# A change to a kernel

A Trainium2 kernel in raw Bass. Each change is traced through the code before it is run; then its result is given, and at the end why.

## The inputs

From the reference program:

~~~python
D_MODEL = 1024
BATCH = 1
SEQ = 256
DEPTH = 2
GRID_W = 64
RMS_EPS = 1e-6
NA_HEADS = 8
NA_HEAD_DIM = 64
NA_WIDTH = NA_HEADS * NA_HEAD_DIM
NA_KR = 8
NA_KC = 16
NA_QC = 16
NA_KCB = 2 * NA_QC
NA_NCB = GRID_W // NA_QC
FN_GROUPS = 8
FN_GROUP_DIM = 64
FN_WIDTH = FN_GROUPS * FN_GROUP_DIM
EVEN_IN = 3 * NA_WIDTH + FN_WIDTH
EVEN_MIX = NA_WIDTH + FN_WIDTH
ML_HEADS = 8
ML_QK_DIM = 64
ML_V_DIM = 128
ML_QK_WIDTH = ML_HEADS * ML_QK_DIM
ML_WIDTH = ML_HEADS * ML_V_DIM
ML_CHUNK = 64
ODD_IN = 2 * ML_QK_WIDTH + 2 * ML_WIDTH + 4 * ML_HEADS
MOE_GROUPS = 4
MOE_EXPERTS_PER_GROUP = 8
MOE_EXPERTS = MOE_GROUPS * MOE_EXPERTS_PER_GROUP
MOE_TOP_K = 2
MOE_FF = 512
MOE_BLOCK = 256
N_EVEN = (DEPTH + 1) // 2
N_ODD = DEPTH // 2
kernel_name = 'hybrid_natten_fnet_mlstm_hmoe_encoder'
_drawn_inputs = setup_inputs
def setup_inputs(seed: int = 0) -> dict:
    key = jax.random.key(seed)
    ks = jax.random.split(key, 21)
    nrm = lambda k, shape, scale: scale * jax.random.normal(k, shape, jnp.float32)
    gate_base = jnp.asarray([0.0, 3.0, 0.0, 3.0], jnp.float32)[None, :, None]
    od_gate_bias = (gate_base + nrm(ks[9], (N_ODD, 4, ML_HEADS), 0.1)).reshape(N_ODD, 4 * ML_HEADS)
    return {
        'x': nrm(ks[0], (BATCH, SEQ, D_MODEL), 1.0),
        'ev_norm': 1.0 + nrm(ks[1], (N_EVEN, D_MODEL), 0.05),
        'ev_w_in': nrm(ks[2], (N_EVEN, D_MODEL, EVEN_IN), D_MODEL ** -0.5),
        'ev_q_gain': 1.0 + nrm(ks[3], (N_EVEN, NA_HEAD_DIM), 0.05),
        'ev_k_gain': 1.0 + nrm(ks[4], (N_EVEN, NA_HEAD_DIM), 0.05),
        'ev_rel_bias': nrm(ks[5], (N_EVEN, NA_HEADS, 2 * NA_KR - 1, 2 * NA_KC - 1), 0.1),
        'ev_w_out': nrm(ks[6], (N_EVEN, EVEN_MIX, D_MODEL), EVEN_MIX ** -0.5),
        'od_norm': 1.0 + nrm(ks[7], (N_ODD, D_MODEL), 0.05),
        'od_w_in': nrm(ks[8], (N_ODD, D_MODEL, ODD_IN), D_MODEL ** -0.5),
        'od_gate_bias': od_gate_bias,
        'od_h_gain': 1.0 + nrm(ks[10], (N_ODD, ML_WIDTH), 0.05),
        'od_w_out': nrm(ks[11], (N_ODD, ML_WIDTH, D_MODEL), ML_WIDTH ** -0.5),
        'moe_norm': 1.0 + nrm(ks[12], (DEPTH, D_MODEL), 0.05),
        'moe_w_rg': nrm(ks[13], (DEPTH, D_MODEL, MOE_GROUPS), D_MODEL ** -0.5),
        'moe_b_rg': nrm(ks[14], (DEPTH, MOE_GROUPS), 0.01),
        'moe_w_re': nrm(ks[15], (DEPTH, D_MODEL, MOE_EXPERTS), D_MODEL ** -0.5),
        'moe_b_re': nrm(ks[16], (DEPTH, MOE_EXPERTS), 0.01),
        'moe_w_gate': nrm(ks[17], (DEPTH, MOE_EXPERTS, D_MODEL, MOE_FF), D_MODEL ** -0.5),
        'moe_w_up': nrm(ks[18], (DEPTH, MOE_EXPERTS, D_MODEL, MOE_FF), D_MODEL ** -0.5),
        'moe_w_down': nrm(ks[19], (DEPTH, MOE_EXPERTS, MOE_FF, D_MODEL), MOE_FF ** -0.5),
    }
def setup_inputs(seed=0):
    import zlib
    import numpy as np
    out = dict(_drawn_inputs(seed))
    spreads = {}
    factors = {}
    for name, (base, spread) in spreads.items():
        noise = np.random.default_rng([zlib.crc32(name.encode()), seed]).standard_normal(out[name].shape)
        drawn = base * np.exp(spread * noise) if base else spread * noise
        out[name] = jnp.asarray(drawn.astype(out[name].dtype))
    for name, factor in factors.items():
        out[name] = (out[name] * factor).astype(out[name].dtype)
    return out
~~~

## The kernel

This version passes the check below. Parts that the changes do not touch are left out, as marked.

~~~python
from contextlib import ExitStack
import numpy as np
import concourse.bass as bass
from concourse import mybir
P = 128
F32 = mybir.dt.float32
I32 = mybir.dt.int32
ALU = mybir.AluOpType
ACT = mybir.ActivationFunctionType
AX = mybir.AxisListType.X
ENG = mybir.EngineType
D = 1024
T = 256
TT = T // P
DC = D // P
EPS = 1e-6
GRID_W = 64
HEADS = 8
HP = HEADS // 2
NA_DH = 64
# ... lines 21 to 24 left out
ML_DV = 128
VE = ML_DV + 1
GROUPS, PER_GROUP, FF = 4, 8, 512
EXPERTS = GROUPS * PER_GROUP
ROUTE = GROUPS + EXPERTS
QUAD = 4
QUADS = EXPERTS // QUAD
CAP = P // QUAD
MAX_ROUNDS = T // CAP
DN_ROWS = FF // P
COLS = D // QUAD
SLOTS = 11
SLOT = 4096
# ... lines 38 to 44 left out
C_IDENT = 0
C_TRI = C_IDENT + P
# ... lines 47 to 58 left out
C_LAYER = max(C0_SIZE, C1_SIZE)
def shape_constants():
# ... lines 61 to 68 left out
    l0 = np.zeros((P, C_LAYER), np.float32)
# ... lines 70 to 85 left out
    l1 = np.zeros((P, C_LAYER), np.float32)
# ... lines 87 to 89 left out
    bw0 = np.where(tt[:, :P] <= s, 0.0, NEG)
    fw1 = np.where(tt[:, :P] >= s, 0.0, NEG)
    l1[:, C1_MASK:C1_SEL] = np.concatenate([fw0, bw1, bw0, fw1], axis=1)
    for h in range(HEADS):
# ... lines 94 to 100 stand in the diff
        def sb(name, width, dt=F32):
            return ctx.enter_context(nc.sbuf_tensor(name, [P, width], dt))
        def sem(name):
            return ctx.enter_context(nc.semaphore(name))
        mem = sb("mem", SLOTS * SLOT + AREA)
        x = sb("x", TT * D)
# ... lines 107 to 110 left out
        w_route = sb("w_route", 2 * DC * ROUTE)
        b_route = sb("b_route", 2 * ROUTE)
# ... lines 113 to 116 left out
        psum = ctx.enter_context(nc.psum_tensor("psum", [P, 8, 512], F32))
        def slot(n):
            return mem[:, PLACE[n] * SLOT:(PLACE[n] + 1) * SLOT]
        def carve(at, sizes):
            views, o = {}, 0
            for name, n in sizes:
                views[name] = at[:, o:o + n]
                o += n
            assert o <= at.shape[1], o
            return views
        area = mem[:, SLOTS * SLOT:SLOTS * SLOT + AREA]
        x3 = x[:, :].rearrange("p (t d) -> p t d", t=TT)
        x_in = slot(6)[:, 0:TT * D].rearrange("p (t d) -> p t d", t=TT)
# ... lines 130 to 132 left out
        def xnT_of(n):
            at = area if n % 2 else slot(4) if n == 0 else slot(3)
            return at[:, 0:DC * T].rearrange("p (c t) -> p c t", c=DC)
        ident = cst[:, C_IDENT:C_TRI]
# ... lines 137 to 141 left out
        def bank(b):
            return psum[:, b, :]
        def mbank(b):
            return psum[:, (b + 4) % 8, :]
        n_a = 4 + 2
        n_c = 6 + 2
# ... lines 148 to 154 stand in the diff
        for ph, n_loads in (("A", n_a), ("B", PIECES), ("C", n_c), ("D", PIECES)):
            for j in range(n_loads):
                if ph in RING and j // 3 == LOOP_AT:
                    continue
                n = DENSE[ph][j] if ph in DENSE else RING[ph][j % SLOTS]
                total[n] += 16
                arrived[ph, j] = (landed[n], total[n])
        def dense_slot(ph, j):
            return slot(DENSE[ph][j])
        def piece_slot(ph, n):
            return slot(RING[ph][n % SLOTS])
# ... lines 166 to 169 left out
                                  else (a["od_w_in"], a["od_w_out"], ORDER_C))
            w, b = (w_in, order[j]) if j < len(order) else (w_out, j - len(order))
            rows = "(p c) n -> p c n" if ph == "C" and j < len(order) else "(c p) n -> p c n"
            return w[0, :, b * 512:(b + 1) * 512].rearrange(rows, p=P)
# ... lines 174 to 179 stand in the diff
        s_gc = sem("gains_copied")
        s_x = sem("x_ready")
        s_xd = sem("x_dealt")
        s_ssq = sem("squares_summed")
# ... lines 184 to 199 left out
        s_qTp = {ph: sem(f"qkT_in_psum_{ph}") for ph in "AC"}
# ... lines 201 to 210 left out
        s_pT = sem("probsT_in_psum")
        s_pTc = sem("probsT_copied")
        s_pv = sem("pv_done")
        s_o = sem("attn_copied")
# ... lines 215 to 224 stand in the diff
        s_gp1 = sem("gate_exp1_ready")
        s_gln = sem("gate_log_ready")
        s_gtk = sem("gates_token_major")
        s_gTp = sem("gatesT_in_psum")
# ... lines 229 to 234 left out
        s_st = sem("st_done")
        s_bc = sem("m_broadcast")
        s_dl = sem("decay_log_ready")
        s_w = sem("decay_exp_ready")
        s_ws = sem("weighted_scores")
        s_nu = sem("num_done")
        s_rd = sem("inv_den_ready")
        s_hf = sem("h_fw_ready")
        s_hb = sem("h_ready")
# ... lines 244 to 247 left out
        s_hTp = sem("hT_in_psum")
        s_hTa = sem("hT_copied")
        A = {**carve(area, [("bias", BIAS_ROWS * HEADS * GRID_W), ("st", 160)]),
             **carve(slot(4), [("xnT", DC * T), ("sq", TT * D)]),
             **carve(slot(5), [("qkT", 8 * T), ("AB", 4 * 2 * T)]),
             **carve(slot(6), [("P", 4 * TT * T), ("PT", 4 * TT * T)]),
             **carve(slot(7), [("u", TT * 2048)]),
# ... lines 255 to 268 stand in the diff
             **carve(area[:, DC * T:DC * T + TT * D], [("L", TT * ROUTE), ("oh", 2 * TT * EXPERTS), ("mask", TT * EXPERTS),
                                                       ("G", TT * EXPERTS), ("rank", TT * EXPERTS), ("st", 64),
                                                       ("Ss", TT * P), ("Gs", TT * P), ("work", 512)])}
        SQ = {0: A["sq"], 1: area[:, DC * T:DC * T + TT * D], 2: C["og"], 3: area[:, DC * T:DC * T + TT * D]}
        u_a = A["u"].rearrange("p (t n) -> p t n", t=TT)
        qkT_a = A["qkT"].rearrange("p (c t) -> p c t", c=8)
# ... lines 275 to 277 left out
        mixT_a = A["mixT"].rearrange("p (c t) -> p c t", c=DC)
        AB = A["AB"].rearrange("p (c n) -> p c n", c=4)
        seqdft = A["lcst"][:, C0_SEQ:C0_CH].rearrange("p (t n) -> p t n", t=TT)
        chdft = A["lcst"][:, C0_CH:C0_MASK].rearrange("p (j n) -> p j n", j=2)
        namask = A["lcst"][:, C0_MASK:C0_SIZE]
        qk_c = C["qk"].rearrange("p (t n) -> p t n", t=TT)
        ve = C["ve"].rearrange("p (t h e) -> p t h e", t=TT, h=HEADS)
        og = C["og"].rearrange("p (t n) -> p t n", t=TT)
        qkT_c = C["qkT"].rearrange("p (c t) -> p c t", c=8)
        W_c = [C[f"W{h}"] for h in range(HEADS)]
        h_c = C["h"].rearrange("p (t n) -> p t n", t=TT)
        fw_c = C["fw"].rearrange("p (b t n) -> p b t n", b=2, t=TT)
        g4_c = C["g4"].rearrange("p (t j r n) -> p t j r n", t=TT, j=4, r=4)
        gtok = C["gtok"].rearrange("p (t n) -> p t n", t=TT)
        gw = C["gw"].rearrange("p (j t d h) -> p j t d h", j=3, t=TT, d=2)
        gT = C["gT"].rearrange("p (j t) -> p j t", j=4)
        F_c = C["F"].rearrange("p (d t) -> p d t", d=2)
        a_c = C["a"].rearrange("p (d t) -> p d t", d=2)
# ... lines 296 to 302 stand in the diff
        sel_c = C["lcst"][:, C1_SEL:C1_SIZE].rearrange("p (h n) -> p h n", h=HEADS)
        L3 = M["L"].rearrange("p (t n) -> p t n", t=TT)
        Ss_m = M["Ss"].rearrange("p (t e s) -> p t e s", t=TT, e=QUAD)
        Gs_m = M["Gs"].rearrange("p (t g s) -> p t g s", t=TT, g=QUAD)
        xT_m = M["xT"].rearrange("p (c s) -> p c s", c=DC)
        hT_m = M["hT"].rearrange("p (k s) -> p k s", k=DN_ROWS)
        h_m = M["h"].rearrange("p (n k) -> p k n", k=DN_ROWS)
        rk3 = M["rank"].rearrange("p (t e) -> p t e", t=TT)
        G3 = M["G"].rearrange("p (t e) -> p t e", t=TT)
# ... lines 312 to 322 left out
        def _(sp):
            sp.dma_start(ident, a["c_common"][:, C_IDENT:C_TRI]).then_inc(s_load["ident"], 16)
# ... lines 325 to 349 left out
            def last_and_more(ph, l):
                s = ms[l]
                n0 = 3 * LOOP_AT
                sp.wait_ge(used[ph], n0 + 3 - SLOTS)
                sp.wait_ge(s["rounds"], 1)
# ... lines 355 to 361 left out
            for n in range(PIECES):
                if n // 3 == LOOP_AT:
                    if n % 3 == 0:
                        last_and_more("B", 0)
                    continue
                if n < 4:
                    sp.wait_ge(used["A"], n + 1)
                elif n == 4:
                    sp.wait_ge(s_qms, 1)
                elif n == 5:
                    sp.wait_ge(s_sc, HP)
                    sp.wait_ge(s_f2, 4)
                elif n < 8:
                    sp.wait_ge(s_o, HP)
                elif n < 10:
                    sp.wait_ge(s_proj["A"], 2 if n == 8 else 4)
                elif n == 10:
                    sp.wait_ge(s_proj["A"], 4)
                else:
                    sp.wait_ge(used["B"], n - SLOTS + 1)
                expert_piece("B", 0, n)
            for j in range(n_c):
                if j < 6:
                    sp.wait_ge(used["B"], PIECES - SLOTS + 1 + j)
                elif j == 6:
                    sp.wait_ge(used["B"], PIECES)
                else:
                    sp.wait_ge(used["C"], 1)
                sp.dma_start(dense_slot("C", j).rearrange("p (c n) -> p c n", c=DC),
                             dense_source("C", j)).then_inc(arrived["C", j][0], 16)
            for n in range(PIECES):
                if n // 3 == LOOP_AT:
# ... lines 394 to 420 stand in the diff
            for g in (0, 2):
                sp.wait_ge(ms[1]["final_v"], g // 2 + 1)
                sp.dma_start(out[0].rearrange("(t p) d -> p t d", p=P)[:, :, g * COLS:(g + 1) * COLS],
# ... lines 424 to 426 left out
        def _(pool):
# ... lines 428 to 444 left out
            pool.tensor_tensor(every, every, namask.unsqueeze(1).broadcast_to([P, BIAS_ROWS * HEADS, GRID_W]),
                               ALU.add).then_inc(s_biasm, 1)
            route = w_route[:, :].rearrange("p (l c n) -> p l c n", l=2, c=DC)
            for l in range(2):
                pool.dma_start(route[:, l, :, 0:GROUPS],
                               a["moe_w_rg"][l].rearrange("(p c) n -> p c n", p=P)).then_inc(s_load["route"], 16)
                pool.dma_start(route[:, l, :, GROUPS:ROUTE],
                               a["moe_w_re"][l].rearrange("(p c) n -> p c n", p=P)).then_inc(s_load["route"], 16)
                pool.dma_start(b_route[:, l * ROUTE:l * ROUTE + GROUPS],
                               bcast(a["moe_b_rg"][l], GROUPS)).then_inc(s_load["route"], 16)
                pool.dma_start(b_route[:, l * ROUTE + GROUPS:(l + 1) * ROUTE],
                               bcast(a["moe_b_re"][l], EXPERTS)).then_inc(s_load["route"], 16)
# ... lines 457 to 464 left out
            pool.wait_ge(used["B"], PIECES)
            pool.dma_start(C["lcst"], a["c_layer1"]).then_inc(s_load["lc1"], 16)
        @block.scalar
        def _(act):
# ... lines 469 to 474 left out
            def norm(n):
# ... lines 476 to 478 left out
                for t in range(TT):
                    if n == 0:
                        act.wait_ge(s_load["x_low" if t else "x"], 16)
                    nc.scalar.activation(sq[:, t * D:(t + 1) * D], (x3 if n else x_in)[:, t], ACT.Square,
                                         accum_out=small[:, 8 + t:9 + t]).then_inc(s_ssq, 1)
                if n % 2:
                    act.wait_ge(s_load["gmoe"], 32)
                    for p in (2, 3):
                        act.wait_ge(s_xTp, 4 * n + p + 1)
                        for k in range(2):
                            c = 2 * p + k
                            nc.scalar.activation(xnT_of(n)[:, c, :], bank(p)[:, k * T:(k + 1) * T], ACT.Copy,
# ... lines 491 to 493 left out
                act.wait_ge(s_rs, n + 1)
            def inv_rms(t):
                return small[:, 14 + t:15 + t]
# ... lines 497 to 505 stand in the diff
                    for c in range(DC // 2):
                        nc.scalar.activation(xT_m[:, c], bank(6)[:, c * P:(c + 1) * P], ACT.Copy,
                                             scale=g_moe[l][:, c:c + 1]).then_inc(s["xT_a"], 1)
                def last_and_more():
                    act.wait_ge(s["rounds"], 1)
                    extra = act.value_load(extra_i[0:1, l:l + 1], min_val=0, max_val=EXPERTS * (MAX_ROUNDS - 1))
                    with act.Fori(0, extra + 1) as i:
# ... lines 513 to 517 left out
                        nc.scalar.activation(M["sg"], bank(4)[:, 0:P], ACT.Silu).then_inc(s["more_act"], 1)
                        nc.scalar.copy(M["GT"], bank(6)[:, 0:T]).then_inc(s["more_act"], 1)
                        act.wait_ge(s["more_pe"], i * 4 + 4)
                        nc.scalar.copy(M["y"], bank(5)[:, 0:COLS]).then_inc(s["more_act"], 1)
                for e in range(STATIC):
# ... lines 523 to 526 left out
                    act.wait_ge(used[ph], 3 * place(e) + 2)
                    nc.scalar.activation(M["sg"], bank(4)[:, 0:P], ACT.Silu).then_inc(s["silu"], 1)
                    act.wait_ge(s["gtp"], e + 1)
                    nc.scalar.copy(M["GT"], bank(6)[:, 0:T]).then_inc(s["gtc"], 1)
                    if e % QUAD == QUAD - 1 and e + 1 != LOOP_AT:
                        copy_chunks((e + 1) // QUAD)
                    act.wait_ge(used[ph], 3 * place(e) + 3)
                    nc.scalar.copy(M["y"], bank(5)[:, 0:COLS]).then_inc(s["y"], 1)
                act.wait_ge(s["done"], 1)
                for g in (1, 3):
                    total_g, x_g = acc_and_x(l, g)
                    nc.scalar.copy(x_g, total_g).then_inc(s["final_a"], 1)
# ... lines 539 to 543 left out
            for b in range(4):
                act.wait_ge(used["A"], b + 1)
                nc.scalar.activation(u_a[:, 0, b * 512:(b + 1) * 512], mbank(2 * b), ACT.Copy,
                                     scale=inv_rms(0)).then_inc(s_ua["A"], 1)
                if b == 0:
                    act.dma_start(A["lcst"], a["c_layer0"]).then_inc(s_load["lc0"], 16)
# ... lines 550 to 562 left out
            def copy_f1(c):
                act.wait_ge(s_f1, c + 1)
                nc.scalar.copy(AB[:, c], mbank(6 + c % 2)).then_inc(s_f1c, 1)
# ... lines 566 to 590 left out
            moe("B", 0)
            norm(2)
            def copy_u(j):
                act.wait_ge(used["C"], j + 1)
                b = ORDER_C[j]
                src = mbank(BANK_C[j])
                if b < 2:
                    nc.scalar.activation(qk_c[:, 0, b * 512:(b + 1) * 512], src, ACT.Copy,
                                         scale=inv_rms(0)).then_inc(s_ua["C"], 1)
                elif b < 4:
                    nc.scalar.activation(ve[:, 0, 4 * (b - 2):4 * (b - 1), 0:ML_DV],
                                         src.rearrange("p (h e) -> p h e", h=4), ACT.Copy,
                                         scale=inv_rms(0)).then_inc(s_ua["C"], 1)
                else:
                    for t in range(TT):
                        nc.scalar.activation(og[:, t, (b - 4) * 512:(b - 3) * 512],
                                             mbank(BANK_C[j] + t), ACT.Sigmoid, scale=inv_rms(t)).then_inc(s_og, 1)
            copy_u(0)
# ... lines 609 to 612 left out
            copy_u(1)
            def decay_exp(h):
                act.wait_ge(s_dl, h + 1)
# ... lines 616 to 618 left out
            copy_u(2)
            for h in range(HEADS):
                decay_exp(h)
            copy_u(3)
            copy_u(4)
            def forward(h):
                act.wait_ge(s_rd, h + 1)
                if h >= 2:
                    act.wait_ge(s_hb, 2 * (h - 1))
                for t in range(TT):
                    nc.scalar.activation(fw_c[:, h % 2, t], bank(0)[:, t * VE:t * VE + ML_DV], ACT.Copy,
                                         scale=C["st"][:, 4 * h + t:4 * h + t + 1]).then_inc(s_hf, 1)
# ... lines 631 to 638 stand in the diff
                nc.scalar.activation(h_stats(80, h), h_stats(80, h), ACT.Sqrt).then_inc(s_hrt, 1)
            def copy_hT(h):
                act.wait_ge(s_hTp, h + 1)
# ... lines 642 to 654 stand in the diff
                    copy_hT(h - 2)
            h_roots(HEADS - 1)
            copy_hT(HEADS - 2)
            copy_hT(HEADS - 1)
            moe("D", 1)
            for g in (1, 3):
                act.wait_ge(ms[1]["final_a"], g // 2 + 1)
# ... lines 662 to 665 left out
        def _(dve):
# ... lines 667 to 671 left out
            def link(ins):
                ins.then_inc(dvc, 1)
                join(1)
            def norm(n):
                def copy_bank(p):
                    dve.wait_ge(s_xTp, 4 * n + p + 1)
                    for k in range(2):
                        c = 2 * p + k
                        V.tensor_scalar(xnT_of(n)[:, c, :], bank(p)[:, k * T:(k + 1) * T], g_norm(n)[:, c:c + 1],
# ... lines 681 to 686 left out
                V.tensor_scalar(small[:, 10:12], small[:, 8:10], 1.0 / D, EPS, ALU.mult, ALU.add).then_inc(s_ms, 1)
# ... lines 688 to 693 left out
            def inv_rms(t):
                return small[:, 14 + t:15 + t]
            def out_proj(ph):
                q = 512 // DC
                for nb in range(2):
                    for t in range(TT):
                        dve.wait_ge(s_proj[ph], 2 * nb + t + 1)
                        dst = x3[:, t].rearrange("p (c q) -> p c q", c=DC)[:, :, nb * q:(nb + 1) * q]
                        V.tensor_tensor(dst, dst, bank(4 + 2 * nb + t).rearrange("p (q c) -> p c q", c=DC),
                                        ALU.add).then_inc(dvc, 1)
                join(4)
                dve.sem_inc(s_x, 1)
            def moe(ph, l):
                s = ms[l]
                st = M["st"]
# ... lines 709 to 717 stand in the diff
                gm = st[:, 8:10]
                link(V.reduce_max(gm, lg, AX))
                gmb = gm.unsqueeze(2).broadcast_to([P, TT, GROUPS])
                ge = st[:, 0:8].rearrange("p (t g) -> p t g", t=TT)
                V.tensor_tensor(ge, lg, gmb, ALU.subtract).then_inc(s["gsub"], 1)
                w = [M["work"][:, j * 64:(j + 1) * 64] for j in range(8)]
                w4 = [v.rearrange("p (t g e) -> p t g e", t=TT, g=GROUPS) for v in w]
                w3 = [v.rearrange("p (t e) -> p t e", t=TT) for v in w]
# ... lines 726 to 731 left out
                link(V.reduce_max(st[:, 10:12], g1, AX))
# ... lines 733 to 735 left out
                for t in range(TT):
                    le = L3[:, t, GROUPS:ROUTE].rearrange("p (g e) -> p g e", g=GROUPS)
                    V.tensor_tensor(w4[2][:, t], le, g2[:, t].unsqueeze(2).broadcast_to([P, GROUPS, PER_GROUP]),
                                    ALU.add).then_inc(dvc, 1)
                join(2)
                oh = [M["oh"][:, j * 64:(j + 1) * 64].rearrange("p (t e) -> p t e", t=TT) for j in range(2)]
                m3 = M["mask"].rearrange("p (t e) -> p t e", t=TT)
                def top(src, vmax):
                    link(V.reduce_max(vmax, src, AX))
                    for t in range(TT):
                        V.scalar_tensor_tensor(w3[4][:, t], src[:, t], vmax[:, t:t + 1], rankw,
                                               ALU.is_equal, ALU.mult).then_inc(dvc, 1)
                    join(2)
                    link(V.reduce_max(st[:, 12:14], w3[4], AX))
                def one_hot(j):
                    for t in range(TT):
                        V.tensor_scalar(oh[j][:, t], w3[4][:, t], st[:, 12 + t:13 + t], None,
                                        ALU.is_equal).then_inc(dvc, 1)
                top(w3[2], st[:, 16:18])
                one_hot(0)
                join(2)
                link(V.scalar_tensor_tensor(w3[5], oh[0], NEG, w3[2], ALU.mult, ALU.add))
                top(w3[5], st[:, 18:20])
                for t in range(TT):
                    V.scalar_tensor_tensor(m3[:, t], w3[4][:, t], st[:, 12 + t:13 + t], oh[0][:, t],
                                           ALU.is_equal, ALU.add).then_inc(s["mask"], 1)
                one_hot(1)
                V.tensor_tensor(st[:, 20:22], st[:, 18:20], st[:, 16:18], ALU.subtract).then_inc(s["esub"], 1)
# ... lines 764 to 770 stand in the diff
                        for k in range(QUAD):
                            e = QUAD * q + k
                            if e == STATIC:
                                continue
                            ins = V.tensor_scalar(Ss_m[:, t, k], slotid[:, 0:CAP], rk3[:, t, e:e + 1], inv_rms(t),
                                                  ALU.is_equal, ALU.mult)
                            if e in (QUAD * q + QUAD - 1, STATIC - 1):
                                ins.then_inc(s["sel"], 1)
                def select_gates(e):
                    for t in range(TT):
                        V.tensor_scalar(Gs_m[:, t], slotid[:, 0:CAP].unsqueeze(1).broadcast_to([P, QUAD, CAP]),
                                        rk3[:, t, e:e + 1], G3[:, t, e:e + 1], ALU.is_equal, ALU.mult).then_inc(s["gsel"], 1)
                def copy_chunks(q):
                    dve.wait_ge(s["disp"], 2 * q + 1)
                    for c in range(DC // 2, DC):
# ... lines 786 to 794 stand in the diff
                link(V.tensor_tensor(st[:, 28:30], st[:, 26:28], st[:, 20:22], ALU.mult))
                V.tensor_tensor(w3[6], oh[0], st[:, 26:28].unsqueeze(2).broadcast_to([P, TT, EXPERTS]), ALU.mult).then_inc(dvc, 1)
                V.tensor_tensor(w3[7], oh[1], st[:, 28:30].unsqueeze(2).broadcast_to([P, TT, EXPERTS]), ALU.mult).then_inc(dvc, 1)
                join(2)
# ... lines 799 to 806 stand in the diff
                def gated(src, silu, n, done):
                    dve.wait_ge(silu, n)
                    link(V.tensor_tensor(M["h"], src, M["sg"], ALU.mult))
                    V.transpose(hT_m, h_m).then_inc(done, 1)
                def last_and_more():
                    dve.wait_ge(s["rounds"], 1)
                    extra = dve.value_load(extra_i[0:1, l:l + 1], min_val=0, max_val=EXPERTS * (MAX_ROUNDS - 1))
                    with dve.Fori(0, extra + 1) as i:
# ... lines 815 to 817 left out
                        for t in range(TT):
                            here = rk3[:, t, bass.ds(e, 1)].broadcast_to([P, CAP])
                            gate = G3[:, t, bass.ds(e, 1)].unsqueeze(2).broadcast_to([P, QUAD, CAP])
                            one = M["work"][:, t * CAP:(t + 1) * CAP]
                            V.tensor_tensor(one, here, slotid[:, bass.ds(first, CAP)], ALU.is_equal).then_inc(s["more_dve"], 1)
                            dve.wait_ge(s["more_dve"], i * 8 + (3 * t + 1))
                            V.tensor_scalar(Ss_m[:, t, 0], one, inv_rms(t), None, ALU.mult).then_inc(s["more_dve"], 1)
# ... lines 825 to 827 left out
                        V.tensor_tensor(M["h"], bank(4)[:, P:2 * P], M["sg"], ALU.mult).then_inc(s["more_dve"], 1)
# ... lines 829 to 858 left out
            for b in range(4):
                dve.wait_ge(used["A"], b + 1)
                V.tensor_scalar(u_a[:, 1, b * 512:(b + 1) * 512], mbank(2 * b + 1), inv_rms(1), None,
                                ALU.mult).then_inc(s_uv["A"], 1)
                if b == 1:
                    dve.wait_ge(s_qsq, 1)
                    link(V.reduce_sum(st[:, 32:64], A["sq"].rearrange("p (g d) -> p g d", d=NA_DH), AX))
                    V.tensor_scalar(st[:, 0:32], st[:, 32:64], 1.0 / NA_DH, EPS, ALU.mult, ALU.add).then_inc(s_qms, 1)
# ... lines 867 to 869 left out
                    for t in range(TT):
                        qk = u_a[:, t, 0:1024].rearrange("p (g d) -> p g d", d=NA_DH)
                        rs = st[:, 32 + 16 * t:48 + 16 * t].unsqueeze(2).broadcast_to([P, 16, NA_DH])
                        V.tensor_tensor(qk, qk, rs, ALU.mult).then_inc(s_qn, 1)
                    dve.wait_ge(s_load["qkgain"], 64)
                if b == 2:
                    for p in range(4):
                        dve.wait_ge(s_qTp["A"], p + 1)
# ... lines 878 to 886 left out
            def row_max(h):
# ... lines 888 to 890 left out
                for t in range(TT):
                    V.tensor_tensor(P_a[:, h % 4, t].rearrange("p (r k) -> p r k", k=GRID_W),
                                    mbank(h % 4)[:, t * T:(t + 1) * T].rearrange("p (r k) -> p r k", k=GRID_W),
                                    bias_a[:, 2 - 2 * t:6 - 2 * t, h, :], ALU.add).then_inc(dvc, 1)
# ... lines 895 to 935 left out
            def copy_u(j):
                dve.wait_ge(used["C"], j + 1)
                b = ORDER_C[j]
                src = mbank(BANK_C[j] + 1)
                if b < 2:
                    V.tensor_scalar(qk_c[:, 1, b * 512:(b + 1) * 512], src, inv_rms(1), None,
                                    ALU.mult).then_inc(s_uv["C"], 1)
                else:
                    V.tensor_scalar(ve[:, 1, 4 * (b - 2):4 * (b - 1), 0:ML_DV],
                                    src.rearrange("p (h e) -> p h e", h=4), inv_rms(1), None,
                                    ALU.mult).then_inc(s_uv["C"], 1)
# ... lines 947 to 949 left out
            for t in range(TT):
                V.scalar_tensor_tensor(gtok[:, t], mbank(7)[:, t * 32:(t + 1) * 32], inv_rms(t), b_gates[:, :],
                                       ALU.mult, ALU.add).then_inc(dvc, 1)
# ... lines 953 to 960 left out
            V.memset(ve[:, :, :, ML_DV:VE], 1.0).then_inc(s_gtk, 1)
            link(V.memset(C["g4"], 0.0))
            dve.wait_ge(s_gex, 1)
            V.tensor_scalar(gw[:, 1], gw[:, 1], 1.0, None, ALU.add).then_inc(s_gp1, 1)
# ... lines 965 to 980 left out
            for d in range(2):
                lf = gTi[:, d, 1, :] if d == 0 else gTi[:, d, 1, ::-1]
                V.tensor_tensor_scan(way(F_c, d), one8, lf, 0.0, ALU.mult, ALU.add).then_inc(dvc, 1)
# ... lines 984 to 994 left out
            def decay(h):
                dve.wait_ge(s_bc, h // 4 + 1)
                for o, d, stile, t0, n in SEG:
                    V.scalar_tensor_tensor(W_c[h][:, o:o + n], mbank(h % 4)[:, d * T + t0:d * T + t0 + n],
                                           aT[:, 0, d, stile, h:h + 1], mlmask[:, o:o + n], ALU.add, ALU.min).then_inc(dvc, 1)
                join(4)
                dve.sem_inc(s_dl, 1)
            def weigh(h):
                dve.wait_ge(s_w, h + 1)
                dve.wait_ge(s_st, h // 2 + 1)
# ... lines 1005 to 1010 left out
            def inv_den(h):
                dve.wait_ge(s_nu, h + 1)
# ... lines 1013 to 1018 left out
            def both_ways(h):
                dve.wait_ge(s_hf, 2 * (h + 1))
                for t in range(TT):
                    V.scalar_tensor_tensor(h_c[:, t, h * ML_DV:(h + 1) * ML_DV], bank(1)[:, t * VE:t * VE + ML_DV],
                                           st[:, 4 * h + 2 + t:4 * h + 3 + t], fw_c[:, h % 2, t], ALU.mult, ALU.add).then_inc(s_hb, 1)
            def h_mean_squares(h):
                dve.wait_ge(s_hsq, 2 * (h + 1))
                V.tensor_scalar(h_stats(80, h), h_stats(64, h), 1.0 / ML_DV, EPS, ALU.mult, ALU.add).then_inc(s_hms, 1)
            def h_normed(h):
                dve.wait_ge(s_hrt, h + 1)
                link(V.reciprocal(h_stats(64, h), h_stats(80, h)))
                for t in range(TT):
                    o = slice(h * ML_DV, (h + 1) * ML_DV)
                    V.scalar_tensor_tensor(h_c[:, t, o], h_c[:, t, o], st[:, 64 + 8 * t + h:65 + 8 * t + h],
                                           og[:, t, o], ALU.mult, ALU.mult).then_inc(s_hn, 1)
# ... lines 1034 to 1036 left out
            for p in range(4):
                dve.wait_ge(s_qTp["C"], p + 1)
# ... lines 1039 to 1043 left out
            for h in range(HEADS):
# ... lines 1045 to 1053 left out
                if h == 2:
                    copy_u(5)
# ... lines 1056 to 1058 left out
            moe("D", 1)
        @block.tensor
        def _(pe):
            def mm(out_, lhsT, rhs, start=True, stop=True):
                return nc.tensor.matmul(out_, lhsT, rhs, start=start, stop=stop)
            def two_chunks_T(to, p, src):
                for c in range(2):
                    for t in range(TT):
                        k = 2 * p + c
                        last = nc.tensor.transpose(to[:, (2 * c + t) * P:(2 * c + t + 1) * P],
                                                   src[:, t, k * P:(k + 1) * P], ident)
                return last
            def x_T(n):
                if n == 0:
                    for t in range(TT):
                        pe.wait_ge(s_load["x_low" if t else "x"], 16)
                        for c in range(DC):
                            o = (c % 2 * TT + t) * P
                            ins = nc.tensor.transpose(bank(c // 2)[:, o:o + P], x_in[:, t, c * P:(c + 1) * P], ident)
                            if t and c % 2:
                                ins.then_inc(s_xTp, 1)
# ... lines 1080 to 1083 left out
            def dense_block(ph, j, lhs, b0, chunk0=None, chunk_sem=s_xTv):
# ... lines 1085 to 1087 left out
                for t in range(TT):
                    for c in range(DC):
# ... lines 1090 to 1093 left out
                        last = mm(bank(b0 + t), lhs[:, c, t * P:(t + 1) * P], w[:, c, :], c == 0, c == DC - 1)
                last.then_inc(used[ph], 1)
            def moe(ph, l):
                s = ms[l]
                x_T(2 * l + 1)
                pe.wait_ge(s_load["route"], 128)
                route = w_route[:, :].rearrange("p (l c n) -> p l c n", l=2, c=DC)
                for c in range(DC):
                    if c < DC // 2:
# ... lines 1103 to 1111 stand in the diff
                for g in range(QUAD - 1):
                    x_to_sum(g)
# ... lines 1114 to 1120 stand in the diff
                mm(count, ones, m3[:, 0], True, False)
                mm(count, ones, m3[:, 1], False, True).then_inc(s["count"], 1)
                x_to_sum(QUAD - 1).then_inc(s["more_slots"], 1)
                def gather(out_, c, rhs):
                    for t in range(TT):
                        last = mm(out_, x3[:, t, c * P:(c + 1) * P], rhs[t], t == 0, t == TT - 1)
                    return last
                ORDER_R = (*range(DC // 2, DC), *range(DC // 2))
                def one_half(j, w_slot, k, ready=None):
                    for r in ORDER_R:
                        if ready is not None:
                            ready(r)
                        for g in range(QUAD):
                            last = mm(bank(4)[g * CAP:(g + 1) * CAP, j * P:(j + 1) * P], xT_m[:, r, k * CAP:(k + 1) * CAP],
                                      w_slot[:, r * FF + g * P:r * FF + (g + 1) * P], r == ORDER_R[0], r == ORDER_R[-1])
                    return last
                def gate_up(g_slot, u_slot, k, ready=None):
                    for r in ORDER_R:
                        if ready is not None:
                            ready(r)
                        for g in range(QUAD):
# ... lines 1142 to 1144 left out
                            last = mm(bank(4)[g * CAP:(g + 1) * CAP, 0:2 * P].rearrange("p (j n) -> p j n", j=2),
                                      xT_m[:, r, k * CAP:(k + 1) * CAP], both, r == ORDER_R[0], r == ORDER_R[-1])
                    return last
                def keep_going():
                    for _ in range(3):
                        mm(bank(7), ident, cst[:, 0:512])
                def down(d_slot, waits=()):
                    for r in range(DN_ROWS):
                        if waits and r % 2 == 0:
                            pe.wait_ge(*waits[r // 2])
                        for g in range(QUAD):
                            last = mm(bank(5)[g * CAP:(g + 1) * CAP, 0:COLS], hT_m[:, r, :],
                                      d_slot[:, r * D + g * COLS:r * D + (g + 1) * COLS], r == 0, r == DN_ROWS - 1)
                    return last
                def gates_T():
                    for t in range(TT):
                        last = nc.tensor.transpose(bank(6)[:, t * P:(t + 1) * P],
                                                   M["Gs"][:, t * P:(t + 1) * P], ident)
                    return last
                def combine(half_done=None):
                    for t in range(TT):
                        for g in range(QUAD):
                            last = nc.tensor.matmul(bank(g)[:, t * COLS:(t + 1) * COLS], M["GT"][g * CAP:(g + 1) * CAP, t * P:(t + 1) * P],
                                                    M["y"][g * CAP:(g + 1) * CAP, :], start=False, stop=True,
# ... lines 1169 to 1172 left out
                def gather_quad(q):
                    pe.wait_ge(s["sel"], 2 * (q + 1))
                    for half in (1, 0):
                        if half == 0 and q:
                            pe.wait_ge(s["gtc"], QUAD * q)
                        for c in range(4 * half, 4 * half + 4):
                            last = gather(bank(6 + half)[:, c % 4 * P:(c % 4 + 1) * P], c,
                                          [M["Ss"][:, t * P:(t + 1) * P] for t in range(TT)])
                        last.then_inc(s["disp"], 1)
                def last_and_more():
                    g_slot, u_slot, d_slot = (piece_slot(ph, 3 * LOOP_AT + kind) for kind in range(3))
                    pe.wait_ge(s["rounds"], 1)
# ... lines 1185 to 1198 left out
                for e in range(STATIC):
# ... lines 1200 to 1211 left out
                    if e in APART:
                        one_half(0, piece_slot(ph, n), k, chunk_ready if k == 0 else None).then_inc(used[ph], 1)
                    else:
                        pe.wait_ge(*arrived[ph, n + 1])
                        gate_up(piece_slot(ph, n), piece_slot(ph, n + 1), k,
                                chunk_ready if k == 0 else None).then_inc(used[ph], 5 if e == LOOP_AT else 2)
# ... lines 1218 to 1223 left out
                    if e in APART:
                        pe.wait_ge(*arrived[ph, n + 1])
                        one_half(1, piece_slot(ph, n + 1), k).then_inc(used[ph], 1)
# ... lines 1227 to 1231 left out
                    if e == STATIC - 1:
                        down(piece_slot(ph, n + 2), ((s_hd, 16 * (l + 1)), arrived[ph, n + 2])).then_inc(used[ph], 1)
                    else:
                        pe.wait_ge(*arrived[ph, n + 2])
                        down(piece_slot(ph, n + 2)).then_inc(used[ph], 1)
# ... lines 1237 to 1242 left out
            pe.wait_ge(s_load["ident"], 16)
            pe.wait_ge(s_load["gains"], 32)
            nc.tensor.transpose(mbank(3)[:, 0:G_ROWS], g_rows[0:G_ROWS, :], ident[0:G_ROWS, 0:G_ROWS]).then_inc(s_gr, 1)
# ... lines 1246 to 1252 left out
            for p in range(4):
                two_chunks_T(mbank(p), p, u_a).then_inc(s_qTp["A"], 1)
# ... lines 1255 to 1274 left out
            def channel_dft(c):
# ... lines 1276 to 1280 left out
                mm(mbank(7)[:, 0:T], chdft[:, 1, :], AB[:, c, T:2 * T], False, True).then_inc(s_f2, 1)
# ... lines 1282 to 1338 left out
            out_rows(0, 0, range(HP)).then_inc(s_proj["A"], 1)
            out_rows(0, 1, range(HP)).then_inc(s_proj["A"], 1)
            pe.wait_ge(*arrived["A", 5])
            for t in range(TT):
                out_rows(1, t, (*range(HP, DC), *range(HP))).then_inc(s_proj["A"], 1)
# ... lines 1344 to 1386 left out
            pe.wait_ge(s_dl, 4)
            m_on_all(1)
            part(3, 2, 1, range(DC)).then_inc(used["C"], 1)
            pe.wait_ge(s_dl, HEADS)
            for p in range(4):
                two_chunks_T(mbank(p), p, qk_c).then_inc(s_qTp["C"], 1)
# ... lines 1393 to 1395 left out
            def ml_scores(p):
# ... lines 1397 to 1403 left out
                last.then_inc(s_st, 1)
            def numerators(h):
# ... lines 1406 to 1409 left out
                else:
                    pe.wait_ge(s_hf, 2 * h)
                    pe.wait_ge(s_hb, 2 * h)
# ... lines 1413 to 1423 left out
                mm(bb[:, VE:2 * VE], w[:, T + P:2 * T], v[1]).then_inc(s_nu, 1)
            def head_T(h):
# ... lines 1426 to 1434 left out
                last.then_inc(s_hTp, 1)
            def project(h):
# ... lines 1437 to 1441 left out
                for nb in range(2):
                    w = dense_slot("C", 6 + nb).rearrange("p (c n) -> p c n", c=DC)
                    for t in range(TT):
                        last = mm(bank(4 + 2 * nb + t), mixT_c[:, h, t * P:(t + 1) * P], w[:, h, :], h == 0, h == HEADS - 1)
                        if h == HEADS - 1:
                            last.then_inc(s_proj["C"], 1)
# ... lines 1448 to 1459 left out
            part(5, 2, 1, range(4, DC)).then_inc(used["C"], 1)
# ... lines 1461 to 1493 left out
~~~

## The check

Each version is built for the chip and then run in the instruction-level simulator with its race detector on. The run must end, and the outputs must be finite and agree with the reference within bounds. A version can fail by a data race, a semaphore race, a deadlock, NaN or inf, wrong values, a read of memory that it has not written, or a refusal by the build. The simulator fills memory that was never written with NaN and refuses most reads of bytes that still belong to an earlier tile.

## Change 1, to the kernel above

~~~diff
--- before.py
+++ after.py
@@ -94,7 +94,7 @@
         l1[h % 4 * 32 + h, C1_SEL + h * P:C1_SEL + (h + 1) * P] = 1.0
     return common, l0, l1
 AREA = 4128
-PLACE = (0, 1, 2, 3, 4, 5, 8, 9, 6, 10, 7)
+PLACE = (0, 2, 4, 6, 8, 10, 9, 7, 5, 3, 1)
 def build(nc, a, out):
     ctx = ExitStack()
     with ctx:
@@ -148,7 +148,7 @@
         ORDER_C = (0, 1, 4, 5, 2, 3)
         BANK_C = (0, 2, 4, 6, 4, 6)
         DENSE = {"A": (0, 1, 2, 3, 8, 9), "C": (8, 9, 10, 0, 1, 2, 7, 8)}
-        RING = {"B": tuple(range(SLOTS)), "D": (0, 4, 1, 2, 3, 9, 6, 10, 5, 7, 8)}
+        RING = {"B": tuple(range(SLOTS)), "D": (0, 1, 2, 9, 10, 4, 6, 5, 7, 8, 3)}
         landed = [sem(f"landed_{n}") for n in range(SLOTS)]
         used = {ph: sem(f"used_{ph}") for ph in "ABCD"}
         total, arrived = [0] * SLOTS, {}
@@ -174,6 +174,8 @@
         s_load = {n: sem(f"loaded_{n}") for n in
                   ("x", "x_low", "ident", "cst", "lc0", "lc1", "bias", "qkgain", "gains", "gmoe", "route", "gates")}
         s_half = sem("landed_A_first_half")
+        s_route = sem("logits_in_psum_by_expert")
+        s_routec = sem("logits_copied_by_expert")
         s_hd = sem("half_of_last_down_landed")
         s_warm = sem("warm_tile_ready")
         s_gr = sem("gains_in_psum")
@@ -215,10 +217,11 @@
         s_proj = {ph: sem(f"projected_{ph}") for ph in "AC"}
         def moe_sems(l):
             return {n: sem(f"{n}_{l}") for n in
-                    ("logits", "gsub", "gexp", "esub", "eexp", "mask", "rank", "count", "rounds",
+                    ("mask", "rounds",
                      "sel", "gsel", "disp", "xT_a", "xT_v", "silu", "hT", "gtp", "gtc", "y", "done", "final_a", "final_v",
                      "more_slots", "more_done", "more_landed", "more_pe", "more_act", "more_dve")}
-        ms = [moe_sems(0), moe_sems(1)]
+        once_a_layer = {n: sem(n) for n in ("logits", "gsub", "gexp", "esub", "eexp", "rank", "count")}
+        ms = [{**moe_sems(l), **once_a_layer} for l in range(2)]
         s_gt = sem("gates_done")
         s_gab = sem("gate_abs_ready")
         s_gex = sem("gate_exp_ready")
@@ -255,14 +258,12 @@
              **carve(slot(10), [("mixT", DC * T), ("lcst", C_LAYER)])}
         C = {**carve(area, [("gtok", TT * 32), ("gw", 3 * TT * 16), ("gT", 4 * T), ("F", 2 * T), ("a", 2 * T),
                             ("nM", 2 * T), ("E", 2 * T), ("aT", 64), ("st", 160)]),
-             **carve(slot(9), [(f"W{h}", 3 * T) for h in range(HEADS // 2)]),
-             **carve(slot(10), [(f"W{h}", 3 * T) for h in range(HEADS // 2, HEADS)]),
-             **carve(slot(3), [("xnT", DC * T), ("qkT", 8 * T)]),
-             **carve(slot(4), [("qk", TT * 1024), ("lcst", C_LAYER)]),
-             **carve(slot(5), [("og", TT * D), ("h", TT * D)]),
-             **carve(slot(6), [("ve", TT * HEADS * VE), ("fw", 2 * TT * P)])}
-        C["mixT"] = area[:, TT * 32 + 3 * TT * 16:][:, 0:DC * T]
-        C["squares"] = area[:, TT * 32 + 3 * TT * 16 + DC * T:][:, 0:4 * TT * P]
+             **carve(slot(9), [(f"W{h}", 3 * T) for h in range(5)]),
+             **carve(slot(10), [(f"W{h}", 3 * T) for h in range(5, HEADS)]),
+             **carve(slot(3), [("xnT", DC * T), ("qk", TT * 1024)]),
+             **carve(slot(4), [("ve", TT * HEADS * VE), ("lcst", C_LAYER)]),
+             **carve(slot(5), [("og", TT * D), ("qkT", 8 * T)]),
+             **carve(slot(6), [("fw", 2 * TT * P), ("h", TT * D)])}
         C["g4"] = area[:, TT * 32 + 3 * TT * 16 + 4 * T:][:, 0:TT * 4 * P]
         M = {**carve(area[:, 0:DC * T], [("xT", DC * P), ("GT", TT * P), ("y", COLS), ("sg", P), ("h", P),
                                          ("hT", DN_ROWS * CAP)]),
@@ -296,7 +297,7 @@
         nM = C["nM"].rearrange("p (d t) -> p d t", d=2)
         E_c = C["E"].rearrange("p (d t) -> p d t", d=2)
         aT = C["aT"].rearrange("p (k d t h) -> p k d t h", k=2, d=2, t=TT)
-        mixT_c = C["mixT"].rearrange("p (c t) -> p c t", c=DC)
+        mixT_c = C["qk"].rearrange("p (c t) -> p c t", c=DC)
         def h_stats(o, h):
             return C["st"][:, o:o + 2 * HEADS].rearrange("p (t h) -> p t h", t=TT)[:, :, h]
         mlmask = C["lcst"][:, C1_MASK:C1_SEL]
@@ -394,27 +395,16 @@
                     if n % 3 == 0:
                         last_and_more("D", 1)
                     continue
-                if n == 0:
-                    sp.wait_ge(used["C"], 4)
-                elif n == 1:
-                    sp.wait_ge(s_qTp["C"], 4)
-                    sp.wait_ge(s_dl, HEADS)
-                elif n < 4:
-                    sp.wait_ge(used["C"], n + 3)
-                elif n == 4:
-                    sp.wait_ge(s_st, HEADS // 2)
-                elif n == 5:
-                    sp.wait_ge(s_nu, HEADS // 2)
+                if n < 3:
+                    sp.wait_ge(used["C"], n + 4)
+                elif n < 6:
+                    sp.wait_ge(s_nu, HEADS)
                 elif n == 6:
-                    sp.wait_ge(s_nu, HEADS)
-                    sp.wait_ge(s_hb, 2 * HEADS)
+                    sp.wait_ge(s_hTp, HEADS)
                 elif n == 7:
-                    sp.wait_ge(s_nu, HEADS)
-                elif n == 8:
                     sp.wait_ge(s_hn, 2 * HEADS)
-                    sp.wait_ge(s_hTp, HEADS)
                 elif n < 11:
-                    sp.wait_ge(s_proj["C"], 2 if n == 9 else 4)
+                    sp.wait_ge(s_proj["C"], 2 if n == 8 else 4)
                 else:
                     sp.wait_ge(used["D"], n - SLOTS + 1)
                 expert_piece("D", 1, n)
@@ -497,9 +487,9 @@
             def moe(ph, l):
                 s = ms[l]
                 norm(2 * l + 1)
-                act.wait_ge(s["gsub"], 1)
+                act.wait_ge(s["gsub"], l + 1)
                 nc.scalar.activation(M["st"][:, 0:8], M["st"][:, 0:8], ACT.Exp).then_inc(s["gexp"], 1)
-                act.wait_ge(s["esub"], 1)
+                act.wait_ge(s["esub"], l + 1)
                 nc.scalar.activation(M["st"][:, 20:22], M["st"][:, 20:22], ACT.Exp).then_inc(s["eexp"], 1)
                 def copy_chunks(q):
                     act.wait_ge(s["disp"], 2 * q + 2)
@@ -631,8 +621,7 @@
             def h_squares(h):
                 act.wait_ge(s_hb, 2 * (h + 1))
                 for t in range(TT):
-                    o = (h % 4 * TT + t) * P
-                    nc.scalar.activation(C["squares"][:, o:o + P], h_c[:, t, h * ML_DV:(h + 1) * ML_DV],
+                    nc.scalar.activation(C["qk"][:, (2 * h + t) * P:(2 * h + t + 1) * P], h_c[:, t, h * ML_DV:(h + 1) * ML_DV],
                                          ACT.Square, accum_out=C["st"][:, 64 + 8 * t + h:65 + 8 * t + h]).then_inc(s_hsq, 1)
             def h_roots(h):
                 act.wait_ge(s_hms, h + 1)
@@ -642,13 +631,12 @@
                 nc.scalar.activation(mixT_c[:, h, :], bank(2 + h % 2)[:, 0:T], ACT.Copy,
                                      scale=g_cols[:, G_HEADS + h:G_HEADS + h + 1]).then_inc(s_hTa, 1)
             for h in range(HEADS):
-                if h == 3:
-                    copy_u(5)
                 forward(h)
                 if h:
                     h_roots(h - 1)
                 h_squares(h)
                 if h == 3:
+                    copy_u(5)
                     copy_hT(0)
                     copy_hT(1)
                 elif h > 3:
@@ -709,9 +697,11 @@
                 norm(2 * l + 1)
                 dve.wait_ge(s_load["route"], 128)
                 dve.wait_ge(s_load["cst"], 16)
-                dve.wait_ge(s["logits"], 1)
-                for t in range(TT):
-                    V.scalar_tensor_tensor(L3[:, t], bank(4 + t)[:, 0:ROUTE], inv_rms(t),
+                dve.wait_ge(s_route, l + 1)
+                V.tensor_copy(M["work"][0:ROUTE, 0:T], bank(4)[0:ROUTE, 0:T]).then_inc(s_routec, 1)
+                dve.wait_ge(s["logits"], l + 1)
+                for t in range(TT):
+                    V.scalar_tensor_tensor(L3[:, t], bank(5)[:, t * ROUTE:(t + 1) * ROUTE], inv_rms(t),
                                            b_route[:, l * ROUTE:(l + 1) * ROUTE], ALU.mult, ALU.add).then_inc(dvc, 1)
                 join(2)
                 lg = L3[:, :, 0:GROUPS]
@@ -764,7 +754,7 @@
                 join(2)
                 dve.wait_ge(s["mask"], 2)
                 link(V.tensor_scalar(w3[6], m3, 1e4, -1e4, ALU.mult, ALU.add))
-                dve.wait_ge(s["rank"], 1)
+                dve.wait_ge(s["rank"], l + 1)
                 link(V.tensor_tensor(rk3, bank(4)[:, 288:352].rearrange("p (t e) -> p t e", t=TT), w3[6], ALU.add))
                 def select(q):
                     for t in range(TT):
@@ -786,9 +776,9 @@
                         V.tensor_scalar(xT_m[:, c], bank(7)[:, c % 4 * P:(c % 4 + 1) * P],
                                         g_moe[l][:, c:c + 1], None, ALU.mult).then_inc(s["xT_v"], 1)
                 select(0)
-                dve.wait_ge(s["gexp"], 1)
+                dve.wait_ge(s["gexp"], l + 1)
                 link(V.reduce_sum(st[:, 22:24], ge, AX))
-                dve.wait_ge(s["eexp"], 1)
+                dve.wait_ge(s["eexp"], l + 1)
                 link(V.tensor_scalar(st[:, 24:26], st[:, 20:22], 1.0, None, ALU.add))
                 link(V.tensor_tensor(st[:, 24:26], st[:, 24:26], st[:, 22:24], ALU.mult))
                 link(V.reciprocal(st[:, 26:28], st[:, 24:26]))
@@ -799,8 +789,8 @@
                 link(V.tensor_tensor(G3, w3[6], w3[7], ALU.add))
                 select_gates(0)
                 copy_chunks(0)
-                dve.wait_ge(s["count"], 1)
-                link(V.reduce_max(st[:, 30:31], bank(5)[:, 64:96], AX))
+                dve.wait_ge(s["count"], l + 1)
+                link(V.reduce_max(st[:, 30:31], bank(5)[:, 96:128], AX))
                 link(V.tensor_tensor(st[:, 32:40], thr, st[:, 30:31].broadcast_to([P, MAX_ROUNDS]), ALU.is_lt))
                 link(V.reduce_sum(st[:, 31:32], st[:, 32:40], AX))
                 V.tensor_scalar(extra_i[:, l:l + 1], st[:, 31:32], float(EXPERTS), None, ALU.mult).then_inc(s["rounds"], 1)
@@ -1103,9 +1093,12 @@
                         pe.wait_ge(s_xTv, (l + 1) * DC + l * DC // 2 + c + 1)
                     else:
                         pe.wait_ge(s_xTa, l * DC // 2 + c - DC // 2 + 1)
-                    for t in range(TT):
-                        last = mm(bank(4 + t)[:, 0:ROUTE], xnT_of(1)[:, c, t * P:(t + 1) * P],
-                                  route[:, l, c, :], c == 0, c == DC - 1)
+                    last = mm(bank(4)[0:ROUTE, 0:T], route[:, l, c, :], xnT_of(1)[:, c, :], c == 0, c == DC - 1)
+                last.then_inc(s_route, 1)
+                pe.wait_ge(s_routec, l + 1)
+                for t in range(TT):
+                    last = nc.tensor.transpose(bank(5)[:, t * ROUTE:(t + 1) * ROUTE], M["work"][0:ROUTE, t * P:(t + 1) * P],
+                                               ident[0:ROUTE, 0:ROUTE])
                 last.then_inc(s["logits"], 1)
                 def x_to_sum(g):
                     return mm(bank(g).rearrange("p (t q c) -> p t q c", t=TT, c=DC), ident, x_by_rows(g))
@@ -1114,7 +1107,7 @@
                 pe.wait_ge(s_load["cst"], 16)
                 pe.wait_ge(s["mask"], 2)
                 m3 = M["mask"].rearrange("p (t e) -> p t e", t=TT)
-                rank, count = bank(4)[:, 288:352], bank(5)[:, 64:96]
+                rank, count = bank(4)[:, 288:352], bank(5)[:, 96:128]
                 mm(rank[:, 0:32], tri, m3[:, 0])
                 mm(rank[:, 32:64], ones, m3[:, 0], True, False)
                 mm(rank[:, 32:64], tri, m3[:, 1], False, True).then_inc(s["rank"], 1)
~~~

### Trace

1. The hunks in order.
 - `PLACE` reorders which 4096-column strip of `mem` each slot names.
 - `RING["D"]` reorders the slots of the layer-1 expert pieces.
 - `s_route`, `s_routec` are new semaphores; seven per-layer ones become single ones shared by both layers.
 - The `C` views move: W0-4 in slot 9, W5-7 in 10; `xnT`,`qk` in 3; `ve`,`lcst` in 4; `og`,`qkT` in 5; `fw`,`h` in 6; `mixT` and `squares` leave `area` for `qk`.
 - SP's waits before D pieces 0-10 change.
 - ACT waits become `l + 1`; squares go to `C["qk"]`; `copy_u(5)` moves after `h_squares(3)`.
 - DVE copies bank 4 into `M["work"]` and reads logits from bank 5; count columns become 96:128.
 - PE computes logits expert-major in bank 4, then transposes into bank 5.

2. `PLACE`. The values 0,2,4,6,8,10,9,7,5,3,1 are a permutation of 0..10, so no two slots share a strip. `gate_up` forms `both` from two slots in unseen lines. If that is one access pattern, its step is the difference of places times 4096. Phase B neighbours, with wrap 10 to 0: 2,2,2,2,2,-1,-2,-2,-2,-2,-1. Phase D places are 0,2,4,3,1,8,9,10,7,5,6: steps 2,2,-1,-2,7,1,1,-3,-2,1,-6. The largest is 28672 elements. The Trainium skill's page "SBUF — State Buffer" puts the code generation failure at 32768, so these fit. The old ring also had a +7 step (place 3 to 10).

3. Sizes in `C`. Slot 9: 5·768 = 3840. Slot 10: 2304. Slot 3: 2048+2048 = 4096. Slot 5: 2048+2048 = 4096. Slot 6: 512+2048 = 2560. Slot 4: 2·8·129 = 2064 plus `C_LAYER`. Does `carve` assert? Its constants are partly unseen; the mask is 3T = 768 and the selector 8·128 = 1024, together 1792; the layer-0 part is 1024+256+64 = 1344. 2064+1792 = 3856 fits unless an unseen constant adds more than 240 columns; no printed view of `lcst` uses more.

4. First writes in the new places. `xnT_of(2)` is `slot(3)[:, 0:DC * T]`, matching `C["xnT"]`. `qk` takes the upper half of slot 3 and is written only by `copy_u`, after `used["C"]`, which PE increments after all of phase B. W4 moves to slot 9, whose dense weight is j=1; slot 10's is j=2, so W4's bytes are freed earlier than before. `decay(4)` still waits for `s_bc` 2. `lcst` is fetched after `pool.wait_ge(used["B"], PIECES)`, so slot 4's last piece is spent. The ones column and the value columns of `ve` are disjoint from `lcst`.

5. `squares` and `mixT` both in `qk`. Head h writes squares at columns 256h..256h+255, and `mixT_c[:, h, :]` is the same 256 columns. Could a square overwrite a finished mixT block? For h=0 squares fill 0:256, then the chain s_hsq, s_hms, s_hrt, s_hn, s_hTp leads to `copy_hT(0)`, so the square write comes first. h=3 and h=7 work at 768:1024 and 1792:2048 alike. Other heads never touch that block, so `project(h)` is safe. The remaining reader of `qk` is PE's `two_chunks_T(mbank(p), p, qk_c)`; all four are printed before the scores and numerators. `h_squares(0)` waits `s_hb`, which follows `s_nu`, a later PE matmul, and matmuls complete in program order. Closed.

6. D loads, by slot.
 - n=0,1,2 use slots 0,1,2, dense C blocks 3,4,5, freed at `used["C"]` 4,5,6; `n + 4` gives exactly these.
 - n=3,4,5 use 9,10,4. Numerators are the last readers of W and `ve`; mask and selector were read before `decay` and `m_on_all` finished, earlier in the same chain. `s_nu` 8 covers them.
 - n=6 uses slot 6. `fw` is read by `both_ways`, `h` by squares, `h_normed` and `head_T`; `s_hTp` 8 is last.
 - n=7 uses slot 5. `og` is read by `h_normed`, 16 increments in all; `qkT` is read by scores ahead of `s_nu`.
 - n=8 uses slot 7, the first half of w_out (nb=0), done at `s_proj` 2; n=9 uses slot 8, done at 4.
 - n=10 uses slot 3, where `mixT` is read by projection until 4.
 From n=11 the wait is `used["D"]`, n-10, which matches any ring of eleven. C targets 8,9,10,0,1,2,7,8 are untouched, and `total` follows the new ring automatically.

7. `copy_u(5)` later on ACT. It writes `ve[:, 0, 4:8]` (block 3), needed first by `numerators(4)`, and frees bank 2 = `mbank(6)`. Before it ACT now runs `forward(3)` (`s_rd` 4), `h_roots(2)` and `h_squares(3)` (`s_hb` 8). These need numerators(3), which read `ve` head 3 from block 2. PE's `part(5, ...)` uses banks 2 and 3, and head_T uses bank 2 + h%2, so it must follow the copy. Does PE wait for this copy, for head_T(0), before issuing numerators(3)? That order lies in lines 1461-1493, which are left out. No printed line shows such a cycle; ACT's `copy_hT(0)` also stands after `h_squares(3)`, so nothing printed drains head_T earlier. It stays a residual risk.

8. New logits. `mm(bank(4)[0:ROUTE, 0:T], route[:, l, c, :], xnT_of(1)[:, c, :])`: lhsT [128,36], rhs [128,256], out [36,256], 256 fp32 columns, under one bank. Start at c=0, stop at c=7. `s_route` rides on the last matmul. DVE waits `l + 1`, copies 36 partitions to `work[0:36, 0:256]`, increments `s_routec`; PE waits `l + 1`. The transposes take [36,128] with `ident[0:36, 0:36]` into [128,36] at bank 5 columns 0:36 and 36:72. All written before read; PE is stalled while DVE reads bank 4, so no bank conflict.

9. Does `work` overlap anything live? It sits at 968:1480 of the block `SQ[1]`/`SQ[3]` shares. ACT's squares write there first; the DVE sums use `small[:, 8:10]`, and `inv_rms` precedes in `norm`. The wait on `s_ssq` is in left-out lines, but `s_ms` consumes its result and PE's x transposes feed the logits. Later DVE writes to `work` follow `dve.wait_ge(s["logits"], l + 1)`, after PE's reads.

10. Count at bank 5 96:128 versus logits at 0:72: disjoint. Its `start` clears bits, not data, and PE reaches it only after `mask` 2, long after DVE has read L. Rank in bank 4 columns 288:352 likewise follows the copy. The value of L is bank·inv_rms + bias, as before, token-major.

11. Shared semaphores. Each of logits, gsub, gexp, esub, eexp, rank, count gains 1 per layer; every printed wait is now `l + 1`. Could layer 1's increment meet layer 0's wait? Layer 1 starts after layer 0's expert results are added to x, so no. `mask`, `sel` and others stay per layer.

12. Weighing. No printed line gives a fault. The riskiest new access is squares and mixT sharing `qk`, closed by `copy_hT` waiting on `s_hTp`; the open doubts are PE's unseen order around `copy_u(5)` and the exact `C_LAYER`. The forecast is that the version will pass.

Verdict before the run: it passes the check (chance of passing: 80 in 100).

### Result

The version passed the check. It also gave the right result on a Trainium2 chip.

## Why change 1 passed

A near version failed with a data race:

~~~text
PsumBankConflict: PSUM bank conflict (core 0): PE WRITE(psum) and the earlier PE WRITE(psum) both use PSUM bank 4, partitions 0-31, and nothing orders them: the earlier instruction is PE instruction #237 and engine PE is only synchronized with PE instructions through #236. PSUM collision: two Tensor Engine matmuls from different row tiles (stationary operands at SBUF partitions 0 and 64, tiling mode 64x128) write the same PSUM bank quadrant (partitions 0-127 and 0-127) without ordering. The PE array runs different row tiles of one tiling mode concurrently; on trn2 this is NRT error 1004 (PSUM_COLLISION) at 4 or more fp32 columns per matmul and silently wrong sums at 1-2 columns.
[cut]
~~~

From that version to this one (the hunks that bear on the fault; 4 others are left out):

~~~diff
--- before.py
+++ after.py
@@ -488,8 +488,4 @@
                 s = ms[l]
                 norm(2 * l + 1)
-                act.wait_ge(s_route, l + 1)
-                for o in (0, 64):
-                    ins = nc.scalar.copy(M["work"][o:o + ROUTE, 0:T], bank(4)[o:o + ROUTE, 0:T])
-                ins.then_inc(s_routec, 1)
                 act.wait_ge(s["gsub"], l + 1)
                 nc.scalar.activation(M["st"][:, 0:8], M["st"][:, 0:8], ACT.Exp).then_inc(s["gexp"], 1)
@@ -702,7 +698,9 @@
                 dve.wait_ge(s_load["route"], 128)
                 dve.wait_ge(s_load["cst"], 16)
+                dve.wait_ge(s_route, l + 1)
+                V.tensor_copy(M["work"][0:ROUTE, 0:T], bank(4)[0:ROUTE, 0:T]).then_inc(s_routec, 1)
                 dve.wait_ge(s["logits"], l + 1)
                 for t in range(TT):
-                    V.scalar_tensor_tensor(L3[:, t], bank(4 + t)[:, T:T + ROUTE], inv_rms(t),
+                    V.scalar_tensor_tensor(L3[:, t], bank(5)[:, t * ROUTE:(t + 1) * ROUTE], inv_rms(t),
                                            b_route[:, l * ROUTE:(l + 1) * ROUTE], ALU.mult, ALU.add).then_inc(dvc, 1)
                 join(2)
@@ -1096,13 +1094,10 @@
                     else:
                         pe.wait_ge(s_xTa, l * DC // 2 + c - DC // 2 + 1)
-                    o = c % 2 * 64
-                    last = mm(bank(4)[o:o + ROUTE, 0:T], route[:, l, c, :], xnT_of(1)[:, c, :], c < 2, c >= DC - 2)
+                    last = mm(bank(4)[0:ROUTE, 0:T], route[:, l, c, :], xnT_of(1)[:, c, :], c == 0, c == DC - 1)
                 last.then_inc(s_route, 1)
-                parts = M["work"][:, 0:T]
                 pe.wait_ge(s_routec, l + 1)
                 for t in range(TT):
-                    for o in (0, 64):
-                        last = mm(bank(4 + t)[:, T:T + ROUTE], parts[o:o + ROUTE, t * P:(t + 1) * P],
-                                  ident[o:o + ROUTE, o:o + ROUTE], o == 0, o == 64)
+                    last = nc.tensor.transpose(bank(5)[:, t * ROUTE:(t + 1) * ROUTE], M["work"][0:ROUTE, t * P:(t + 1) * P],
+                                               ident[0:ROUTE, 0:ROUTE])
                 last.then_inc(s["logits"], 1)
                 def x_to_sum(g):
~~~

The near version broke where it makes the logits token-major. The near version formed two partial sums and added them through PE from `parts[o:o + ROUTE, ...]` with `o` at 0 and 64, both into `bank(4 + t)[:, T:T + ROUTE]`. The message reports two matmuls with stationary operands at partitions 0 and 64, mode 64x128, writing bank 4. Among the printed lines, only the two `o` trips of t = 0 do that. The message gives the rule, and the PSUM page of the Trainium skill agrees: different row tiles of one tiling mode must not write one bank quadrant without ordering, since the array runs them concurrently. Issue order on PE does not supply that ordering.

This version sums all eight chunks in one group, `c == 0, c == DC - 1`, over full 128-row operands. It then transposes `M["work"][0:ROUTE, t * P:(t + 1) * P]` for both t. Both stationary operands start at partition 0, so both writes to bank 5 (columns 0:36 and 36:72) come from one row tile. `combine` also uses operands at `g * CAP`, but each g writes its own `bank(g)`, which protects it.

`s_routec` orders the DVE copy before the transposes, and `s["logits"]` orders them before the DVE read.

The trace in hindsight. The forecast was right, but the deciding risk was not examined. Step 8 checked shapes, banks and semaphores and wrote that the transposes take [36,128] with `ident[0:36, 0:36]`; it never asked which row tile each operand occupies, and step 12 named `qk` sharing as the riskiest access instead. 

Step 4 is false where it says `qk` "is written only by `copy_u`": `h_squares` writes `C["qk"]`, and `copy_hT` writes `mixT_c`, a view of it, as step 5 itself uses. 

Step 1 is too broad where it says that SP's waits before D pieces 0-10 change: piece 0 still waits for `used["C"]` 4 and piece 10 still waits for `s_proj["C"]` 4.

Steps 3, 7 and 9 rested partly on left-out lines: `C_LAYER`, PE's order around `copy_u(5)`, and the wait on `s_ssq`. The pass settles that the build accepted the sizes and that the new place of `copy_u(5)` did not deadlock; the chip result was right too.

To carry over. When a change splits a matmul's contraction over operands at different start partitions, check which PSUM bank each row tile writes: two row tiles of one tiling mode into one bank quadrant need ordering or separate banks or quadrants, while operands at one start partition do not raise this conflict.
